# A change to a kernel

A Trainium2 kernel in raw Bass for eight cores. Each change is traced through the code before it is run; then its result is given, and at the end why.

## The inputs

From the reference program:

~~~python
D_MODEL = 1024
BATCH = 4
SEQ = 8192
DEPTH = 1
DEC_BATCH = 8
DEC_SEQ = 32
PAST_LEN = 4096
CHUNK = 64
D_MIX = D_MODEL
M_HEADS = 4
M_DIM = (D_MIX // 2) // M_HEADS
A_HEADS = 8
A_KV_HEADS = 2
A_GROUP = A_HEADS // A_KV_HEADS
A_DIM = (D_MIX // 2) // A_HEADS
WINDOW = 128
WIN_CHUNKS = WINDOW // CHUNK
D_FF = 4 * D_MODEL
EPS = 1e-6
M_W = M_HEADS * M_DIM
A_QW = A_HEADS * A_DIM
A_KW = A_KV_HEADS * A_DIM
SPLITS = (M_W, M_W, M_W, M_W, M_HEADS, M_HEADS, A_QW, A_KW, A_KW)
N_IN = sum(SPLITS)
def setup_inputs(seed: int = 0) -> dict:
    key = jax.random.key(seed)
    ks = jax.random.split(key, 24)
    f32 = jnp.float32
    wb = min(WINDOW, PAST_LEN)
    def nrm(k, shape, scale):
        return jax.random.normal(k, shape, f32) * scale
    b_i = nrm(ks[13], (DEPTH, M_HEADS), 0.1)
    b_f = jnp.linspace(3.0, 6.0, M_HEADS, dtype=f32)[None, :] + nrm(ks[14], (DEPTH, M_HEADS), 0.1)
    return {
        'x_prompt': nrm(ks[0], (BATCH, SEQ, D_MODEL), 1.0),
        'x_sample': nrm(ks[1], (DEC_BATCH, DEC_SEQ, D_MODEL), 1.0),
        'c_prompt': nrm(ks[2], (BATCH, D_MODEL), 1.0),
        'c_sample': nrm(ks[3], (DEC_BATCH, D_MODEL), 1.0),
        'cache_swa_k': nrm(ks[4], (DEPTH, DEC_BATCH, wb, A_KV_HEADS, A_DIM), 1.0),
        'cache_swa_v': nrm(ks[5], (DEPTH, DEC_BATCH, wb, A_KV_HEADS, A_DIM), 1.0),
        'state_mlstm_C': nrm(ks[6], (DEPTH, DEC_BATCH, M_HEADS, M_DIM, M_DIM), 0.1),
        'state_mlstm_n': nrm(ks[7], (DEPTH, DEC_BATCH, M_HEADS, M_DIM), 0.1),
        'state_mlstm_m': nrm(ks[8], (DEPTH, DEC_BATCH, M_HEADS), 1.0),
        'w_ada': nrm(ks[9], (DEPTH, D_MODEL, 6 * D_MODEL), 0.5 * D_MODEL ** -0.5),
        'b_ada': nrm(ks[10], (DEPTH, 6 * D_MODEL), 0.02),
        'g_norm1': 1.0 + nrm(ks[11], (DEPTH, D_MODEL), 0.02),
        'w_in': nrm(ks[12], (DEPTH, D_MODEL, N_IN), D_MODEL ** -0.5),
        'b_gates': jnp.concatenate([b_i, b_f], axis=-1),
        'g_q': 1.0 + nrm(ks[15], (DEPTH, A_DIM), 0.02),
        'g_k': 1.0 + nrm(ks[16], (DEPTH, A_DIM), 0.02),
        'sinks': nrm(ks[17], (DEPTH, A_HEADS), 0.5),
        'g_mlstm_out': 1.0 + nrm(ks[18], (DEPTH, M_HEADS, M_DIM), 0.02),
        'w_out': nrm(ks[19], (DEPTH, D_MIX, D_MODEL), D_MIX ** -0.5),
        'g_norm2': 1.0 + nrm(ks[20], (DEPTH, D_MODEL), 0.02),
        'w_up': nrm(ks[21], (DEPTH, D_MODEL, D_FF), D_MODEL ** -0.5),
        'w_down': nrm(ks[22], (DEPTH, D_FF, D_MODEL), D_FF ** -0.5),
    }
~~~

## The kernel

This version passes the check below. Parts that the changes do not touch are left out, as marked.

~~~python
import numpy as np
from contextlib import ExitStack
import concourse.bass as bass
import concourse.mybir as mybir
from concourse.bass_utils import run_bass_kernel_spmd
F32 = mybir.dt.float32
BF16 = mybir.dt.bfloat16
AF = mybir.ActivationFunctionType
ALU = mybir.AluOpType
AX = mybir.AxisListType
D = 1024
KC = 8
DFF = 4096
TS = 32
N_CORES = 8
EPS = 1e-6
TINY = 1e-36
KSCALE = float(128.0 ** -0.5)
# ... lines 19 to 24 stand in the diff
    NPT, NMT = NP // 512, NM // 512
    NBLK = 4 * NMT
    def din(name, shape, dt=F32):
        return nc.dram_tensor(name, list(shape), dt, kind="ExternalInput").ap()
# ... lines 29 to 45 stand in the diff
    onp_d = dout("onp", [128, 4]); omp_d = dout("omp", [4, 1])
# ... lines 47 to 50 left out
    with es:
        sems = {}
        def S(name):
            if name not in sems:
                sems[name] = es.enter_context(nc.semaphore(name))
            return sems[name]
        def sb(name, shape, dt):
# ... lines 58 to 74 stand in the diff
        xrs = sb("xrs", [128, KC, TS], F32)
# ... lines 76 to 80 left out
        hTp = [uT[:, 8 * i:8 * i + 8, :] for i in range(2)]
# ... lines 82 to 87 left out
        sqf = sb("sq", [128, KC * 128], F32)
        sq = sqf[:, :].rearrange("p (c t) -> p c t", t=128)
# ... lines 90 to 105 left out
        gz = sb("gz", [128, 4, 8], F32); lf = sb("lf", [128, 4, 4], F32)
        A12 = sb("A12", [128, 32], F32); G = sb("G", [128, 20], F32)
# ... lines 108 to 119 stand in the diff
        prev = lambda k: 4 if k == 0 else (k - 1) % 3
        ni = lambda k: k
        hTk = lambda k: hT[k % 2][:, :, 0:Tk(k)]
        tile_of = lambda k: (k - 1) // 4
        place = {}
# ... lines 125 to 133 left out
        def x1v(k):
            return xrs[:, :, :] if k == 0 else xb[k % 2][:, :, :]
# ... lines 136 to 167 left out
        def tensor_program(e):
# ... lines 169 to 200 left out
            def mod(j):
                e.wait_ge(S("ld_wa%d" % (j % 4)), 16 * (j // 4 + 1))
                pb = ring(("mod", j), "d_mod", j + 1)
                for q in range(4):
                    for kc in range(KC):
                        i = e.matmul(pb[:, q * 2:q * 2 + 2], lhsT=wa[j % 4][:, kc, q * 128:(q + 1) * 128], rhs=siluT[:, kc, :], start=(kc == 0), stop=(kc == KC - 1))
                i.then_inc(S("p_mod"), 1)
            def n1(i_, T):
                e.wait_ge(S("d_r1"), i_ + 1)
                pb = ring(("n1", i_), "a_rs1", 2 * i_ + 1)
                e.matmul(pb[:, 0:T], lhsT=ones_f[:, :], rhs=rs1[:, 0:T], start=True, stop=True).then_inc(S("p_n1"), 1)
            def n2(k):
                T = Tk(k)
                e.wait_ge(S("d_r2"), k + 1)
                pb = ring(("n2", k), "a_rs2", 2 * k + 1)
                e.matmul(pb[:, 0:T], lhsT=ones_f[:, :], rhs=rs2[:, 0:T], start=True, stop=True).then_inc(S("p_n2"), 1)
            def n1p(t):
                e.wait_ge(S("d_rp"), 4 * t + 4)
                e.matmul(ring(("n1p", t), "a_rsp", 2 * t + 1), lhsT=ones_f[:, :], rhs=rsp[t % 2], start=True, stop=True).then_inc(S("p_np"), 1)
            def pz(t):
                e.wait_ge(S("a_hgp"), t + 1)
# ... lines 222 to 230 stand in the diff
                e.wait_ge(S("d_vp"), 4 * t + 4)
                e.wait_ge(S("a_kp4"), 4 * t + 4)
                pp = ring2(("stp", t), "d_chp", 2 * t + 3)
                for h in range(4):
                    for b in range(4):
                        i = e.matmul(pp[:, h // 2, (h % 2) * 129:(h % 2 + 1) * 129], lhsT=Kp4[b][:, h * 128:(h + 1) * 128], rhs=vx4[b][:, h, :], start=(b == 0), stop=(b == 3))
                i.then_inc(S("p_stp"), 1)
# ... lines 238 to 247 stand in the diff
            def pgates_b(t):
                e.wait_ge(S("d_gtp"), 11 * t + 3)
                pp = pairs[place[("gtp", t)]]
# ... lines 251 to 253 left out
            def pgates_c(t):
                e.wait_ge(S("d_gtp"), 11 * t + 8)
                pp = pairs[place[("gtp", t)]]
                e.matmul(pp[:, 0, 256:264], lhsT=ones_f[0:4, :], rhs=RH[:, :], start=True, stop=True).then_inc(S("p_mbp"), 1)
            def aq(k):
                e.wait_ge(S("d_hg"), k + 1)
                tokmm(ring(("aq", k), "d_qn", k + 1), hTk(k), C_AQ, 512, Tk(k)).then_inc(S("p_aq"), 1)
            def qk(k, c0, key, rel, sem):
                T = Tk(k)
                pb = ring((key, k), rel, k + 1)
# ... lines 264 to 267 left out
            def vv(k):
                tokmm(ring(("v", k), "d_v", k + 1), hTk(k), C_V, 512, Tk(k)).then_inc(S("p_v"), 1)
            def oo(k):
                tokmm(ring(("o", k), "a_sg", 3 * k + 1), hTk(k), C_O, 512, Tk(k)).then_inc(S("p_o"), 1)
            def akvg(k):
                e.wait_ge(S("d_hg"), k + 1)
                rel = ("d_kn", 1 if k == 0 else 2) if k in (0, NBLK) else ("a_akv", 3 * (k + 1) + 3)
                tokmm(ring(("akv", k), rel[0], rel[1]), hTk(k), C_AK, 264, Tk(k)).then_inc(S("p_akv"), 1)
# ... lines 276 to 284 left out
            def gates_a(k):
                T = Tk(k)
                e.wait_ge(S("a_g"), 2 * k + 2)
                pb = ring(("gt", k), "d_gt", 10 * k + 10)
                e.matmul(pb[0:T, 0:4], lhsT=maskT[0:T, 0:T], rhs=lf[0:T, 0, :], start=True, stop=True)
                e.matmul(pb[0:4, 4:5], lhsT=lf[0:T, 0, :], rhs=ones_f[0:T, 0:1], start=True, stop=True).then_inc(S("p_nf"), 1)
            def gates_b(k):
                T = Tk(k)
                e.wait_ge(S("d_gt"), 10 * k + 3)
                e.transpose(out=bank(place[("gt", k)])[0:4, 128:128 + T], in_=A12[0:T, 0:4], identity=ident_f[0:T, 0:T]).then_inc(S("p_at"), 1)
            def gates_c(k):
                e.wait_ge(S("d_gt"), 10 * k + 8)
                e.matmul(bank(place[("gt", k)])[:, 256:264], lhsT=ones_f[0:4, :], rhs=RH[:, :], start=True, stop=True).then_inc(S("p_mb"), 1)
# ... lines 298 to 361 left out
            def mt(k):
# ... lines 363 to 366 left out
                for cc in range(KC):
                    src = qn if cc < 4 else mixB
                    i = e.transpose(out=pt[:, cc * 128:cc * 128 + T], in_=src[0:T, (cc % 4) * 128:(cc % 4 + 1) * 128], identity=ident_b[0:T, 0:T])
                i.then_inc(S("p_mt"), 1)
# ... lines 371 to 378 stand in the diff
                    for kc in range(KC):
                        i = e.matmul(pb[:, cc * 128:cc * 128 + T], lhsT=wout[:, kc, c * 128:(c + 1) * 128], rhs=mixT[:, kc, 0:T], start=(kc == 0), stop=(kc == KC - 1))
                i.then_inc(S("p_wo"), 1)
            pos = {}
            def ffn(k, x):
                u, groups = ffn_upto(k, x, pos)
                for kind, s in groups:
                    if kind == "up":
# ... lines 387 to 391 left out
                        pb = fring(("up", u, s), "a_re", 32 * u + s + 1)
# ... lines 393 to 395 left out
                    elif kind == "ups":
                        if s == 0:
                            e.wait_ge(S("d_h2s"), 1)
                        pb = fring(("ups", s), "a_us", s + 1)
# ... lines 400 to 403 left out
                    elif kind == "dn":
                        c, g = divmod(s, 4)
                        q = 16 * u + 8 + c
                        if g == 0:
                            e.wait_ge(S("ld_fs%d" % (q % 2)), 16 * (q // 2 + 1))
                            pb = fring(("dn", u, c), "d_y", 8 * u + c + 1)
                        if c == 0:
                            e.wait_ge(S("d_sq"), 32 * u + 8 * g + 8)
                        pb = bank(place[("dn", u, c)])
# ... lines 413 to 417 left out
                    else:
                        if s == 0:
                            e.wait_ge(S("d_us"), 8)
                        pb = fring(("dns", s), "d_ys", s + 1)
                        w = fs[s % 2].rearrange("p a b -> p (a b)").rearrange("p (j n) -> p j n", n=128)
                        for j in range(32):
                            i = e.matmul(pb[:, 0:TS], lhsT=w[:, j, :], rhs=uTs[:, j, :], start=(j == 0), stop=(j == 31))
# ... lines 425 to 436 stand in the diff
                if t > 0:
                    pstate(t - 1)
                for b in range(4):
# ... lines 440 to 445 stand in the diff
                        pgates_b(t)
                for b in range(4):
# ... lines 448 to 464 stand in the diff
                main = k <= NBLK
# ... lines 466 to 485 left out
                if main:
# ... lines 487 to 502 left out
                    num(k)
# ... lines 504 to 526 stand in the diff
                    ffn(k, 15)
                    gates_c(k + 1)
                ffn(k, 16)
        def scalar_program(e):
            last = {"sq": None}
# ... lines 532 to 536 left out
            def sq_free():
                if last["sq"] is not None:
                    e.wait_ge(S(last["sq"][0]), last["sq"][1])
            def sq1(i_, x, T):
                sq_free()
                act(sqf[:, 0:8 * T].rearrange("p (t c) -> p c t", c=KC), x, AF.Square, "a_sq1")
                last["sq"] = ("d_r1", i_ + 1)
# ... lines 544 to 595 left out
            def akv(k, pkey, sem, n, sl, T):
                e.wait_ge(S(sem), n)
                p = bank(place[pkey])
                act(vsw[sl][0:T, :, 0:64], p[0:T, 128:256].rearrange("p (k d) -> p k d", d=64), AF.Copy, "a_akv")
                e.wait_ge(S("p_kt"), k + 2)
                act(knb[0:T, :, :, :], p[0:T, 0:128].rearrange("p (k d) -> p k d", d=64).unsqueeze(2).to_broadcast([T, 2, 2, 64]), AF.Copy, "a_akv")
                act(knf[0:T, :], p[0:T, 0:128], AF.Square, "a_akv")
            def krs(k, sl, T):
                e.wait_ge(S("d_kr"), k + 2)
                act(rks[0:T, sl, :], rks[0:T, sl, :], AF.Ln, "a_krs", scale=1.0 / 64, bias=EPS)
                e.wait_ge(S("a_krs"), 2 * k + 3)
                act(rks[0:T, sl, :], rks[0:T, sl, :], AF.Exp, "a_krs", scale=-0.5)
            def kts(j, sl, T):
                e.wait_ge(S("p_kt"), j + 1)
                src = bank(place[("kt", j)]).bitcast(BF16)[:, 0:256].rearrange("p (k t) -> p k t", t=128)[:, :, 0:T]
                if j == 0:
                    act(kTs[sl][:, :, 0:T], src, AF.Copy, "a_kts")
                else:
                    act(kTs[sl][:, :, 0:T], src, AF.Identity, "a_kts", scale=gkp[:, 0:1])
            def gates_ln(k):
                T = Tk(k)
                e.wait_ge(S("d_gt"), 10 * k + 1)
                act(lf[0:T, 0, :], gz[0:T, 0, 4:8], AF.Exp, "a_g", scale=-1.0)
                e.wait_ge(S("a_g"), 2 * k + 1)
                act(lf[0:T, 0, :], lf[0:T, 0, :], AF.Ln, "a_g", bias=1.0)
            def gates_e(k):
                T = Tk(k)
                e.wait_ge(S("d_gt"), 10 * k + 10)
                act(E[k % 2][:, 0:12], G[:, 0:12], AF.Exp, "a_E")
# ... lines 625 to 674 left out
            def ssq(k):
# ... lines 676 to 678 left out
                pp = pairs[place[("num", k)]][0:T, :, 0:258].rearrange("p b (h v) -> p b h v", v=129)[:, :, :, 0:128]
# ... lines 680 to 688 left out
            def ffn(k, x):
                u, groups = ffn_upto(k, x, pos)
                for kind, s in groups:
# ... lines 692 to 697 left out
                    elif kind == "ups":
                        e.wait_ge(S("p_us"), s + 1)
                        act(uTs[:, 4 * s:4 * s + 4, :], bank(place[("ups", s)])[:, 0:4 * TS].rearrange("p (m t) -> p m t", t=TS), AF.Relu, "a_us")
# ... lines 701 to 710 stand in the diff
                pre_sq(1, b)
            for t in range(NPT):
                nxt, nxt2 = t + 1 < NPT, t + 2 < NPT
                if nxt:
                    pre_rs(t + 1)
                pre_g(t)
# ... lines 717 to 724 stand in the diff
                        pre_pass(t + 1, 2 * b, 2 * b + 2)
# ... lines 726 to 747 stand in the diff
                if main:
# ... lines 749 to 760 left out
                if k + 2 <= NBLK:
                    e.wait_ge(S("ld_xb%d" % (k % 2)), 16 * ((k + 2 + 1) // 2))
# ... lines 763 to 787 left out
                    fac(k)
# ... lines 789 to 796 stand in the diff
                ffn(k, 13)
                if k < NBLK:
                    krs(k + 1, slot(k + 1), 128)
                    kts(k + 3, slot(k + 1), 128)
                ffn(k, 14)
# ... lines 802 to 809 stand in the diff
                i = e.tensor_tensor(out=out, in0=a, in1=b, op=op)
                if sem is not None:
                    i.then_inc(S(sem), 1)
            def ts(out, a, s1, op, sem=None, s2=None, op1=None):
                i = e.tensor_scalar(out=out, in0=a, scalar1=s1, scalar2=s2, op0=op) if op1 is None else e.tensor_scalar(out=out, in0=a, scalar1=s1, scalar2=s2, op0=op, op1=op1)
                if sem is not None:
                    i.then_inc(S(sem), 1)
            def stt(out, a, s, b, op0, op1, sem=None):
                i = e.scalar_tensor_tensor(out=out, in0=a, scalar=s, in1=b, op0=op0, op1=op1)
                if sem is not None:
                    i.then_inc(S(sem), 1)
            def cp(out, a, sem=None):
                i = e.tensor_copy(out=out, in_=a)
                if sem is not None:
                    i.then_inc(S(sem), 1)
            def red(out, a, op, sem):
                e.tensor_reduce(out=out, in_=a, axis=AX.X, op=op).then_inc(S(sem), 1)
            def r1(i_, T):
                e.wait_ge(S("a_sq1"), i_ + 1)
                if i_ > 0:
                    e.wait_ge(S("d_h1"), i_)
                red(rs1[:, 0:T], sqf[:, 0:8 * T].rearrange("p (t c) -> p t c", c=KC), ALU.add, "d_r1")
            def h1(i_, x, dst, T):
                e.wait_ge(S("a_rs1"), 2 * i_ + 2)
                tt(dst, x, rs1[:, 0:T].unsqueeze(1).to_broadcast([128, KC, T]), ALU.mult, "d_h1")
# ... lines 835 to 842 left out
            def pre_r(t, b):
                e.wait_ge(S("a_sqp"), 4 * t + b + 1)
                if b == 0 and t >= 2:
                    e.wait_ge(S("d_hp"), 4 * t - 4)
                red(rsp[t % 2][:, b * 128:(b + 1) * 128], sqp[b % 2].rearrange("p (t c) -> p t c", c=KC), ALU.add, "d_rp")
            def pre_h(t, b):
                if b == 0:
                    e.wait_ge(S("a_rsp"), 2 * t + 2)
                    if t >= 2:
                        e.wait_ge(S("p_vp"), 4 * t - 4)
                tt(hTp[t % 2][:, :, b * 128:(b + 1) * 128], px(t, b), rsp[t % 2][:, b * 128:(b + 1) * 128].unsqueeze(1).to_broadcast([128, KC, 128]), ALU.mult, "d_hp")
# ... lines 854 to 901 left out
            def gates_z(k):
                T = Tk(k)
                e.wait_ge(S("p_akv"), k + 1)
                tt(gz[0:T, 0, :], bank(place[("akv", k)])[0:T, 256:264], bgb[0:T, :], ALU.add, "d_gt")
# ... lines 906 to 916 left out
            def gates_nf(k):
                T = Tk(k)
                e.wait_ge(S("p_nf"), k + 1)
                g = bank(place[("gt", k)])
                cp(A12[0:T, 4:8], g[0:T, 0:4], "d_gt")
                e.wait_ge(S("d_gt"), 10 * k + 2)
                tt(A12[0:T, 0:4], gz[0:T, 0, 0:4], A12[0:T, 4:8], ALU.add, "d_gt")
# ... lines 924 to 992 left out
            def den(k):
# ... lines 994 to 1005 left out
                e.wait_ge(S("d_ssr"), k + 1)
                stt(st2[0:T, 12:16], st2[0:T, 8:12], 128.0 * EPS, st2[0:T, 0:4], ALU.mult, ALU.add, "d_den")
            def mix(k):
# ... lines 1009 to 1011 left out
                pp = pairs[place[("num", k)]]
# ... lines 1013 to 1026 left out
            def x2(k, half):
                T = Tk(k)
# ... lines 1029 to 1044 stand in the diff
                if k > 0:
                    e.wait_ge(S("d_h2"), k)
# ... lines 1047 to 1066 left out
            def ffn(k, x):
                u, groups = ffn_upto(k, x, pos)
                for kind, s in groups:
# ... lines 1070 to 1075 left out
                    elif kind == "dn" and s % 4 == 3:
# ... lines 1077 to 1080 left out
                        if c == 0:
                            e.wait_ge(S("d_x2"), 2 * (4 * u + 4) + 2)
                        xv = xr[u % 2][:, c, :]
# ... lines 1084 to 1087 left out
            e.wait_ge(S("ld_c"), 16 * NCONST)
# ... lines 1089 to 1095 left out
            e.memset(mu[:], 0.0).then_inc(S("d_chp"), 1)
            e.wait_ge(S("a_sil"), 1)
            ts(sil_t[:], sil_t[:], 1.0, ALU.add, "d_sil")
            e.wait_ge(S("d_sil"), 1)
# ... lines 1100 to 1114 stand in the diff
            gammas(0, gn1T, 8)
            for b in range(4):
                pre_r(1, b)
            for t in range(NPT):
                nxt, nxt2 = t + 1 < NPT, t + 2 < NPT
                pre_z(t)
# ... lines 1121 to 1126 stand in the diff
                    pre_h(t + 1, 2)
                    pre_h(t + 1, 3)
                pre_nf(t)
                if nxt2:
                    pre_r(t + 2, 0)
                pre_m(t)
# ... lines 1133 to 1140 stand in the diff
                if nxt2:
                    pre_r(t + 2, 3)
# ... lines 1143 to 1168 stand in the diff
                end = 1 <= k <= NBLK + 1
# ... lines 1170 to 1212 left out
                if k == 0:
# ... lines 1214 to 1216 left out
                    cp(nvec[:], ChatS[:, :, 128], "d_nv")
# ... lines 1218 to 1228 stand in the diff
                    hg(k + 2)
                if k < NBLK:
                    kr(k + 1, 128, slot(k + 1))
# ... lines 1232 to 1250 stand in the diff
                ffn(k, 15)
# ... lines 1252 to 1256 left out
                if k == NBLK:
                    e.wait_ge(S("st_outs"), 48)
                    e.wait_ge(S("d_chat"), NBLK + 1)
                    cp(nvec[:], Chat[:, :, 128], "d_nv")
        def gpsimd_program(e):
            def load_wa(j):
                if j >= 4:
                    e.wait_ge(S("p_mod"), j - 3)
                e.dma_start(out=wa[j % 4][:], in_=wada_d[j]).then_inc(S("ld_wa%d" % (j % 4)), 16)
# ... lines 1266 to 1280 stand in the diff
                e.dma_start(out=wdn_s[i], in_=wdn_d[i]).then_inc(S(scr_sem(8 + i)), 16)
            e.dma_start(out=oks_d[0:128 - TS, :], in_=ck_d[TS:128, :]).then_inc(S("cc_out"), 16)
            e.dma_start(out=ovs_d[0:128 - TS, :], in_=cv_d[TS:128, :]).then_inc(S("cc_out"), 16)
            e.wait_ge(S("d_kn"), 1)
            e.dma_start(out=oks_d[128 - TS:128, :], in_=knS).then_inc(S("kv_outs"), 16)
            e.dma_start(out=ovs_d[128 - TS:128, :], in_=vfS).then_inc(S("kv_outs"), 16)
            e.wait_ge(S("d_chat"), 1)
            e.dma_start(out=oCs_d.rearrange("h d v -> d h v"), in_=ChatS[:, :, 0:128]).then_inc(S("st_outs"), 16)
            e.dma_start(out=oms_d, in_=muS[:]).then_inc(S("st_outs"), 16)
            e.wait_ge(S("d_nv"), 1)
            e.dma_start(out=ons_d, in_=nvec[:]).then_inc(S("st_outs"), 16)
            for u in range(NMT):
                if u == NMT - 1:
# ... lines 1294 to 1298 left out
                    e.dma_start(out=omp_d, in_=mu[:]).then_inc(S("st_outp"), 16)
                    e.dma_start(out=onp_d, in_=nvec[:]).then_inc(S("st_outp"), 16)
                for c in range(KC):
                    e.wait_ge(S("d_y"), 8 * u + c + 1)
                    e.dma_start(out=ym_d[u, c], in_=xr[u % 2][:, c, :]).then_inc(S("st_ya" if c < 4 else "st_yb"), 16)
# ... lines 1304 to 1306 left out
                if u + 2 < NMT:
                    e.wait_ge(S("st_ya"), 64 * (u + 1))
                    e.dma_start(out=xr[u % 2][:, 0:4, :], in_=xm_d[u + 2, :, 0:4, :]).then_inc(S("ld_xm%d" % (u % 2)), 16)
                    e.wait_ge(S("st_yb"), 64 * (u + 1))
                    e.dma_start(out=xr[u % 2][:, 4:8, :], in_=xm_d[u + 2, :, 4:8, :]).then_inc(S("ld_xm%d" % (u % 2)), 16)
# ... lines 1312 to 1316 left out
            e.wait_ge(S("kv_outp"), 32)
# ... lines 1318 to 1338 stand in the diff
                    e.wait_ge(S("p_mod"), 12)
# ... lines 1340 to 1343 left out
                if q >= 2:
                    nm, v = slab_free(q - 2)
# ... lines 1346 to 1357 stand in the diff
                e.dma_start(out=xr[t][:, 4:8, :], in_=xm_d[t, :, 4:8, :]).then_inc(S("ld_xr%d" % t), 16)
# ... lines 1359 to 1365 left out
        with nc.Block() as block:
            @block.tensor
            def _(e):
                tensor_program(e)
            @block.scalar
            def _(e):
                scalar_program(e)
            @block.vector
            def _(e):
                vector_program(e)
            @block.gpsimd
            def _(e):
# ... lines 1378 to 1383 left out
def _tables():
# ... lines 1385 to 1391 left out
    tA = np.zeros((128, 2, 4, 128), np.float32)
    tB = np.zeros((128, 2, 4, 128), np.float32)
# ... lines 1394 to 1398 left out
    maskT = (s <= t).astype(np.float32)
    return tA.reshape(128, 2, 512), tB.reshape(128, 2, 512), maskT
def _prep_inputs(inp, NM, NP, n_seq_halves=2):
    f = lambda a: np.ascontiguousarray(a, dtype=np.float32)
    xp = inp["x_prompt"]
    Bn, L, _ = xp.shape
    tA, tB, maskT = _tables()
    pc = lambda w: f(w.reshape(KC, 128, -1).transpose(1, 0, 2))
    xt = lambda x: f(x.reshape(-1, 512, KC, 128).transpose(0, 3, 2, 1))
# ... lines 1408 to 1426 stand in the diff
        bi, half = divmod(core, 2)
        m = dict(common)
        m["xm"] = xt(xp[bi, half * NM:(half + 1) * NM])
        if half == 0:
# ... lines 1431 to 1445 stand in the diff
    inp = {k: np.asarray(v) for k, v in inputs.items()}
    Bn, L, _ = inp["x_prompt"].shape
    NM = L // 2
    NP = NM
    key = (NM, NP)
    if key not in _PROG:
# ... lines 1452 to 1457 left out
    for core in range(N_CORES):
        bi, half = divmod(core, 2)
        y_p[bi, half * NM:(half + 1) * NM] = R[core]["ym"].transpose(0, 3, 1, 2).reshape(NM, D)
    y_s = np.stack([R[c]["ys"].transpose(2, 1, 0).reshape(TS, D) for c in range(N_CORES)], axis=0)
    last = [2 * b + 1 for b in range(Bn)]
# ... lines 1463 to 1474 left out
    return tuple(np.ascontiguousarray(o, dtype=np.float32) for o in outs)
~~~

## The check

Each version is built for the chip and then run in the instruction-level simulator with its race detector on. The run must end, and the outputs must be finite and agree with the reference within bounds. A version can fail by a data race, a semaphore race, a deadlock, NaN or inf, wrong values, a read of memory that it has not written, or a refusal by the build. The simulator fills memory that was never written with NaN and refuses most reads of bytes that still belong to an earlier tile. The race detector takes semaphore waits and drains, with what follows from them, as order. Queue order serves between TensorE's matmuls and transposes, except in the row-tile case below; on another engine it does not order a compute instruction's write after an earlier compute instruction's read, whatever the distance. It also counts as data races, when nothing orders them, two engines on one PSUM bank and 32-partition quadrant, reads included; two matmuls from different row tiles of one tiling mode into one bank and quadrant; and two Pool instructions in which different Q7 cores both read or both write the same 16 partitions, the cores being counted from each operand's start partition. A wait on an engine's compute instruction covers its earlier compute instructions. Most reads of SBUF or PSUM bytes last written under another tensor's name are refused, padding included.

## Change 1, to the kernel above

~~~diff
--- before.py
+++ after.py
@@ -19,6 +19,10 @@
 NA, NB_ = 1288, 1536
 C_K, C_V, C_AK, C_AV, C_G, C_Q, C_O, C_AQ = 0, 512, 1024, 1152, 1280, 1288, 1800, 2312
 NIN = NA + NB_
+CST = (("cT", 16), ("ident", 128), ("maskT", 128), ("flag", 1), ("b_adaT", 48), ("gn1T", 8), ("gn2T", 8), ("bg", 8), ("gq", 1), ("gk", 1),
+       ("gkt", 128), ("sinks", 8), ("gmo", 4), ("stm", 1), ("stnT", 4), ("w_g", 64))
+NCST = sum(n for _, n in CST)
+CAT = {nm: sum(n for _, n in CST[:i]) for i, (nm, _) in enumerate(CST)}
 def build_program(NM, NP):
     nc = bass.Bass("TRN2", target_bir_lowering=False)
     es = ExitStack()
@@ -29,17 +33,14 @@
     def dout(name, shape):
         return nc.dram_tensor(name, list(shape), F32, kind="ExternalOutput").ap()
     xm_d = din("xm", [NMT, 128, KC, 512]); xp_d = din("xp", [NPT, 128, KC, 512]); xs_d = din("xs", [128, KC, TS])
-    flag_d = din("flag", [128, 1])
-    cT_d = din("cT", [128, KC, 2])
-    wada_d = din("w_ada", [12, 128, KC, 512]); badaT_d = din("b_adaT", [128, 48])
-    gn1T_d = din("gn1T", [128, KC]); gn2T_d = din("gn2T", [128, KC])
-    wina_d = din("w_ina", [128, KC, NA]); winb_d = din("w_inb", [128, KC, NB_])
+    xmb_d = din("xmb", [NBLK, 128, KC * 128])
+    cst_d = din("cst", [128, NCST])
+    wada_d = din("w_ada", [12, 128, KC, 512])
+    wk_d = din("w_k", [128, KC, 512]); wv_d = din("w_v", [128, KC, 512]); wr_d = din("w_r", [128, KC, 264])
+    winb_d = din("w_inb", [128, KC, NB_])
     wout_d = din("w_out", [128, KC, D]); wup_d = din("w_up", [8, 128, KC, 512]); wdn_d = din("w_down", [8, 128, 32, 128])
-    bg_d = din("bg", [128, 8]); gq_d = din("gq", [128, 1]); gk_d = din("gk", [128, 1]); gkt_d = din("gkt", [128, 128])
-    sinks_d = din("sinks_b", [128, 8]); gmo_d = din("gmo", [128, 4])
     ck_d = din("ck", [128, 128]); cv_d = din("cv", [128, 128])
-    stC_d = din("stC", [4, 128, 128]); stnT_d = din("stnT", [128, 4]); stm_d = din("stm", [4, 1])
-    ident_d = din("ident", [128, 128]); maskT_d = din("maskT", [128, 128])
+    stC_d = din("stC", [4, 128, 128])
     tblA_d = din("tblA", [128, 2, 512]); tblB_d = din("tblB", [128, 2, 512])
     ym_d = dout("ym", [NMT, KC, 128, 512]); ys_d = dout("ys", [128, KC, TS])
     okp_d = dout("okp", [128, 128]); ovp_d = dout("ovp", [128, 128]); oCp_d = dout("oCp", [4, 128, 128])
@@ -58,17 +59,19 @@
             return es.enter_context(nc.sbuf_tensor("sb_" + name, list(shape), dt))
         pairs = [es.enter_context(nc.psum_tensor("psp%d" % i, [128, 2, 512], F32)) for i in range(4)]
         bank = lambda i: pairs[i // 2][:, i % 2, :]
-        ident_f = sb("ident_f", [128, 128], F32); ident_b = sb("ident_b", [128, 128], BF16)
-        maskT = sb("maskT", [128, 128], F32); ones_f = sb("ones_f", [128, 128], F32)
+        cst = sb("cst", [128, NCST], F32)
+        C = {nm: cst[:, CAT[nm]:CAT[nm] + n] for nm, n in CST}
+        ident_f, maskT, flag, badaT, gn1T, gn2T, bgb = C["ident"], C["maskT"], C["flag"], C["b_adaT"], C["gn1T"], C["gn2T"], C["bg"]
+        gq8, gkp, gkt, esink, gmo, nvec = C["gq"], C["gk"], C["gkt"], C["sinks"], C["gmo"], C["stnT"]
+        cT = C["cT"].rearrange("p (k r) -> p k r", r=2)
+        muS = C["stm"][0:4, :]
+        wg = sb("wg", [128, KC, 8], BF16)
+        ident_b = sb("ident_b", [128, 128], BF16)
+        ones_f = sb("ones_f", [128, 128], F32)
         tblA = sb("tblA", [128, 2, 512], BF16); tblB = sb("tblB", [128, 2, 512], BF16)
-        flag = sb("flag", [128, 1], F32)
-        cT = sb("cT", [128, KC, 2], F32); siluT = sb("siluT", [128, KC, 2], BF16); sil_t = sb("sil_t", [128, KC, 2], F32)
-        badaT = sb("badaT", [128, 48], F32); modT = sb("modT", [128, 48, 2], F32)
-        gn1T = sb("gn1T", [128, KC], F32); gn2T = sb("gn2T", [128, KC], F32)
+        siluT = sb("siluT", [128, KC, 2], BF16); sil_t = sb("sil_t", [128, KC, 2], F32)
+        modT = sb("modT", [128, 48, 2], F32)
         gam = sb("gam", [128, 2, 2, KC], F32)
-        bgb = sb("bgb", [128, 8], F32)
-        gq8 = sb("gq8", [128, 1], F32); gkp = sb("gkp", [128, 1], F32); gkt = sb("gkt", [128, 128], F32)
-        esink = sb("esink", [128, 8], F32); gmo = sb("gmo", [128, 4], F32)
         win = sb("win", [128, KC, NIN], BF16); wout = sb("wout", [128, KC, D], BF16)
         xr = [sb("xr%d" % i, [128, KC, 512], F32) for i in range(2)]
         xb = [sb("xb%d" % i, [128, KC, 128], F32) for i in range(2)]
@@ -108,12 +111,11 @@
         E = [sb("E%d" % i, [128, 20], F32) for i in range(2)]
         MB = sb("MB", [128, 8], F32)
         bm = sb("bm", [4, 1], F32); M4 = sb("M4", [4, 1], F32); RH = sb("RH", [4, 8], F32)
-        mu = sb("mu", [4, 1], F32); muS = sb("muS", [4, 1], F32)
-        sqp = [sqf[:, :], xb[1][:, :, :].rearrange("p c t -> p (c t)")]
+        mu = sb("mu", [4, 1], F32)
+        sqp = [sqf[:, :], wout[:, 0:2, :].rearrange("p a b -> p (a b)").bitcast(F32)]
         rsp = [PmA[:, 2 * i:2 * i + 2, :].rearrange("p a b -> p (a b)").bitcast(F32) for i in range(2)]
-        nvec = sb("nvec", [128, 4], F32)
         sta = sb("sta", [128, 8], F32); st2 = sb("st2", [128, 16], F32); st3 = sb("st3", [128, 8], F32)
-        NCONST = 15
+        NCONST = 1
         Tk = lambda k: TS if k == 0 else 128
         rr = lambda k: 1 if k == 0 else 0
         slot = lambda k: 3 if k == 0 else k % 3
@@ -222,9 +224,11 @@
                 pb = ring(("z", t), "d_gtp", 11 * t + 1)
                 for b in range(4):
                     for kc in range(KC):
-                        i = e.matmul(pb[:, b * 8:b * 8 + 8], lhsT=hTp[t % 2][:, kc, b * 128:(b + 1) * 128], rhs=win[:, kc, C_G:C_G + 8], start=(kc == 0), stop=(kc == KC - 1))
+                        i = e.matmul(pb[:, b * 8:b * 8 + 8], lhsT=hTp[t % 2][:, kc, b * 128:(b + 1) * 128], rhs=wg[:, kc, :], start=(kc == 0), stop=(kc == KC - 1))
                 i.then_inc(S("p_z"), 1)
             def pkv(t, b, c0, key, rel, sem):
+                if t == 0 and b == 0:
+                    e.wait_ge(S("ld_wk" if key == "pk" else "ld_wv"), 16)
                 pb = ring((key, t, b), rel, 4 * t + b + 1)
                 tokmm(pb, hTp[t % 2][:, :, b * 128:(b + 1) * 128], c0, 512, 128).then_inc(S(sem), 1)
             def pstate(t):
@@ -238,10 +242,9 @@
             def pgates_a(t):
                 e.wait_ge(S("a_gp"), 2 * t + 2)
                 pp = ring2(("gtp", t), "d_gtp", 11 * t + 9)
-                for b in range(4):
-                    e.matmul(pp[:, 0, 4 * b:4 * b + 4], lhsT=maskT[:, :], rhs=lf[:, b, :], start=True, stop=(b == 0))
-                    for c in range(b):
-                        e.matmul(pp[:, 0, 4 * b:4 * b + 4], lhsT=ones_f[:, :], rhs=lf[:, c, :], start=False, stop=(c == b - 1))
+                e.matmul(pp[:, 0, 0:16], lhsT=maskT[:, :], rhs=lf[:, :, :], start=True, stop=False)
+                for d in range(1, 4):
+                    e.matmul(pp[:, 0, 4 * d:16], lhsT=ones_f[:, :], rhs=lf[:, 0:4 - d, :], start=False, stop=(d == 3))
                 for b in range(4):
                     i = e.matmul(pp[0:4, 0, 16:17], lhsT=lf[:, b, :], rhs=ones_f[:, 0:1], start=(b == 0), stop=(b == 3))
                 i.then_inc(S("p_nfp"), 1)
@@ -371,8 +374,6 @@
             def wo(k, half):
                 T = Tk(k)
                 e.wait_ge(S("a_mt"), k + 1)
-                if k == 1:
-                    e.wait_ge(S("d_fold"), 1)
                 pb = ring(("wo", k, half), "d_x2", 2 * k + half + 1)
                 for cc in range(4):
                     c = 4 * half + cc
@@ -425,12 +426,14 @@
                         i.then_inc(S("p_ds"), 1)
             e.wait_ge(S("ld_c"), 16 * NCONST)
             e.wait_ge(S("d_sil"), 3)
+            for j in range(2):
+                mod(j)
             n1p(0)
-            for j in range(4):
+            for j in range(2, 4):
                 mod(j)
             for t in range(NPT):
                 if t == 0:
-                    e.wait_ge(S("ld_wina"), 16)
+                    e.wait_ge(S("d_wg"), 1)
                 if t + 1 < NPT:
                     n1p(t + 1)
                 pz(t)
@@ -440,25 +443,28 @@
                     pkv(t, b, C_K, "pk", "a_kp4", "p_kp4")
                     if b == 3:
                         pgates_c(t)
+                        if t == NPT - 1:
+                            n1(ni(0), TS)
                     if b == 1:
                         pgates_a(t)
                     if b == 2:
                         pgates_b(t)
                 for b in range(4):
                     pkv(t, b, C_V, "pv4", "d_vp", "p_vp")
+                    if b == 1 and t == NPT - 1:
+                        n1(ni(1), 128)
                 for j in MODS.get(t, []):
                     mod(j)
+            e.wait_ge(S("ld_wr"), 16)
+            akvg(0)
+            gates_a(0)
             pstate(NPT - 1)
             tokmm(ring(("pkv", 0), "a_akv", 3), hTp[(NPT - 1) % 2][:, :, 384:512], C_AK, 256, 128).then_inc(S("p_pkv"), 1)
             kt(0, 128)
+            gates_b(0)
             kt(1, 128)
-            n1(ni(0), TS)
-            n1(ni(1), 128)
-            akvg(0)
-            gates_a(0)
+            gates_c(0)
             kt(2, TS)
-            gates_b(0)
-            gates_c(0)
             ring_state["pool"] = list(range(2, 8))
             ring_state["at"] = 0
             for k in range(NBLK + 6):
@@ -504,23 +510,18 @@
                     ffn(k, 10)
                     lg(k, 3)
                 ffn(k, 11)
-                if k == 1:
-                    e.wait_ge(S("d_dg"), KC)
-                    pp = ring2(("ga1",), "d_fold", 1)
-                    for c in range(KC):
-                        i = e.matmul(pp[:, c // 4, (c % 4) * 128:(c % 4 + 1) * 128], lhsT=ones_f[:, :], rhs=sq[:, c, :], start=True, stop=True)
-                    i.then_inc(S("p_ga1"), 1)
                 if k < NBLK:
                     akvg(k + 1)
                 if 1 <= k <= NBLK + 1:
                     n2(k - 1)
                 ffn(k, 12)
+                if k < NBLK:
+                    gates_a(k + 1)
                 if main:
                     pv(k, 0)
                     pv(k, 1)
                 ffn(k, 13)
                 if k < NBLK:
-                    gates_a(k + 1)
                     kt(k + 3, 128)
                     ffn(k, 14)
                     gates_b(k + 1)
@@ -701,10 +702,10 @@
             e.wait_ge(S("ld_c"), 16 * NCONST)
             act(sil_t[:], cT[:], AF.Exp, "a_sil", scale=-1.0)
             act(esink[:], esink[:], AF.Exp, "a_sil")
+            for b in range(4):
+                pre_sq(0, b)
             e.wait_ge(S("ld_ck"), 32)
             act(knb[:, :, :, :], knf[:, :].rearrange("p (k d) -> p k d", d=64).unsqueeze(2).to_broadcast([128, 2, 2, 64]), AF.Copy, "a_ckb")
-            for b in range(4):
-                pre_sq(0, b)
             pre_rs(0)
             pre_pass(0, 0, KC)
             for b in range(4):
@@ -717,8 +718,14 @@
                 if nxt2:
                     pre_sq(t + 2, 0)
                     pre_sq(t + 2, 1)
+                if not nxt:
+                    e.wait_ge(S("ld_xs"), 16)
+                    sq1(ni(0), x1v(0), TS)
                 for b in range(4):
                     pre_k(t, b)
+                    if b == 1 and not nxt:
+                        e.wait_ge(S("ld_xb1"), 16)
+                        sq1(ni(1), x1v(1), 128)
                     if b == 3:
                         pre_e(t)
                     if nxt:
@@ -726,22 +733,18 @@
                 if nxt2:
                     pre_sq(t + 2, 2)
                     pre_sq(t + 2, 3)
-            kts(0, 4, 128)
-            akv(-1, ("pkv", 0), "p_pkv", 1, 0, 128)
-            kts(1, 0, 128)
-            krs(-1, 0, 128)
-            e.wait_ge(S("ld_xs"), 16)
-            sq1(ni(0), x1v(0), TS)
             rstd1(ni(0), TS)
-            e.wait_ge(S("ld_xb1"), 16)
-            sq1(ni(1), x1v(1), 128)
             rstd1(ni(1), 128)
             e.wait_ge(S("d_gt"), 1)
+            gates_ln(0)
+            akv(-1, ("pkv", 0), "p_pkv", 1, 0, 128)
+            krs(-1, 0, 128)
+            kts(0, 4, 128)
+            kts(1, 0, 128)
             akv(0, ("akv", 0), "p_akv", 1, 3, TS)
-            gates_ln(0)
+            gates_e(0)
             krs(0, 3, TS)
             kts(2, 3, TS)
-            gates_e(0)
             for k in range(NBLK + 6):
                 main = k <= NBLK
                 end = 1 <= k <= NBLK + 1
@@ -789,8 +792,8 @@
                 ffn(k, 11)
                 if k < NBLK:
                     e.wait_ge(S("d_gt"), 10 * (k + 1) + 1)
+                    gates_ln(k + 1)
                     akv(k + 1, ("akv", k + 1), "p_akv", k + 2, slot(k + 1), 128)
-                    gates_ln(k + 1)
                 if end:
                     rstd2(k - 1)
                 ffn(k, 12)
@@ -802,8 +805,6 @@
                 ffn(k, 15)
                 if k < NBLK:
                     gates_e(k + 1)
-                if k == 1:
-                    last["sq"] = ("p_ga1", 1)
                 ffn(k, 16)
         def vector_program(e):
             def tt(out, a, b, op, sem=None):
@@ -1029,16 +1030,13 @@
                 e.wait_ge(S("p_wo"), 2 * k + half + 1)
                 pb = bank(place[("wo", k, half)]).rearrange("p (c t) -> p c t", t=128)[:, :, 0:T]
                 xv = x2v(k)[:, 4 * half:4 * half + 4, :]
-                if k == 0:
-                    for c in range(4):
-                        stt(xv[:, c, :], pb[:, c, :], modT[:, 16 + 4 * half + c, 1:2], xv[:, c, :], ALU.mult, ALU.add, "d_x2" if c == 3 else None)
-                else:
-                    if half == 0 and (k - 1) % 4 == 0:
-                        if tile_of(k) < 2:
-                            e.wait_ge(S("ld_xr%d" % tile_of(k)), 16 * (NPT // 2) + 32)
-                        else:
-                            e.wait_ge(S("ld_xm%d" % (tile_of(k) % 2)), 32 * (tile_of(k) // 2))
-                    tt(xv, xv, pb, ALU.add, "d_x2")
+                if k > 0 and half == 0 and (k - 1) % 4 == 0:
+                    if tile_of(k) < 2:
+                        e.wait_ge(S("ld_xr%d" % tile_of(k)), 16 * (NPT // 2) + 32)
+                    else:
+                        e.wait_ge(S("ld_xm%d" % (tile_of(k) % 2)), 32 * (tile_of(k) // 2))
+                for c in range(4):
+                    stt(xv[:, c, :], pb[:, c, :], modT[:, 16 + 4 * half + c, rr(k):rr(k) + 1], xv[:, c, :], ALU.mult, ALU.add, "d_x2" if c == 3 else None)
             def r2(k):
                 T = Tk(k)
                 e.wait_ge(S("a_sq2"), k + 1)
@@ -1100,15 +1098,16 @@
             e.reciprocal(out=sil_t[:], in_=sil_t[:]).then_inc(S("d_sil"), 1)
             e.wait_ge(S("d_sil"), 2)
             tt(siluT[:], sil_t[:], cT[:], ALU.mult, "d_sil")
+            cp(wg[:, :, :].rearrange("p k g -> p (k g)"), C["w_g"], "d_wg")
+            for b in range(4):
+                pre_r(0, b)
+            for b in range(4):
+                pre_h(0, b)
             e.wait_ge(S("ld_ck"), 32)
             e.wait_ge(S("d_chp"), 1)
             cp(vsw[4][:, :, 0:64], vf[:, :].rearrange("p (k d) -> p k d", d=64), "d_vs")
             e.wait_ge(S("ld_st"), 16)
             cp(ChatS[:, :, 128], nvec[:], "d_n0")
-            for b in range(4):
-                pre_r(0, b)
-            for b in range(4):
-                pre_h(0, b)
             for j in range(4):
                 mod_add(j)
             e.wait_ge(S("d_mod"), 4)
@@ -1121,6 +1120,8 @@
                 if nxt:
                     pre_h(t + 1, 0)
                     pre_h(t + 1, 1)
+                if not nxt:
+                    r1(ni(0), TS)
                 if t > 0:
                     pre_chat(t - 1)
                 if nxt:
@@ -1133,8 +1134,15 @@
                 if nxt2:
                     pre_r(t + 2, 1)
                 pre_g(t)
+                if not nxt:
+                    e.wait_ge(S("ld_xs"), 16)
+                    h1(ni(0), x1v(0), hTk(0), TS)
+                    hg(0)
+                    r1(ni(1), 128)
                 pre_v(t, 0)
                 pre_v(t, 1)
+                if not nxt:
+                    h1(ni(1), x1v(1), hTk(1), 128)
                 if nxt2:
                     pre_r(t + 2, 2)
                 pre_v(t, 2)
@@ -1143,26 +1151,20 @@
                 pre_v(t, 3)
                 for j in MODS.get(t, []):
                     mod_add(j)
+            gates_z(0)
             pre_chat(NPT - 1)
+            gates_nf(0)
             kr(-1, 128, 0)
             e.wait_ge(S("d_chp"), 2 * NPT + 1)
             ts(Chat[:], Chat[:], flag[:, 0:1], ALU.mult, "d_flag")
+            gates_m(0)
             ts(mu[:], mu[:], flag[0:4, 0:1], ALU.mult, "d_flag")
             e.wait_ge(S("a_akv"), 1)
             ts(vsw[0][:], vsw[0][:], flag[:, 0:1], ALU.mult, "d_flag")
-            r1(ni(0), TS)
-            e.wait_ge(S("ld_xs"), 16)
-            h1(ni(0), x1v(0), hTk(0), TS)
-            hg(0)
-            r1(ni(1), 128)
-            h1(ni(1), x1v(1), hTk(1), 128)
-            hg(1)
-            gates_z(0)
-            gates_nf(0)
-            gates_m(0)
             gates_g(0)
             kr(0, TS, 3)
             kv_keep(0, TS, 3)
+            hg(1)
             e.wait_ge(S("d_flag"), 3)
             for k in range(NBLK + 6):
                 main = k <= NBLK
@@ -1218,11 +1220,6 @@
                     e.wait_ge(S("ld_wout"), 16)
                     for h in range(4):
                         ts(wout[:, h, :], wout[:, h, :], gmo[:, h:h + 1], ALU.mult, "d_wout" if h == 3 else None)
-                if k == 1:
-                    e.wait_ge(S("d_r2"), 1)
-                    e.wait_ge(S("d_ssr"), 2)
-                    for c in range(KC):
-                        ts(sq[:, c, :], ident_f[:, :], modT[:, 16 + c, 0:1], ALU.mult, "d_dg")
                 if k < NBLK:
                     gates_z(k + 1)
                 if k + 2 <= NBLK:
@@ -1232,19 +1229,13 @@
                 if end:
                     h2(k - 1)
                 ffn(k, 12)
+                if k < NBLK:
+                    gates_nf(k + 1)
                 if main:
                     pvn(k)
                     if k == 2:
                         e.memset(vsw[0][:, :, 64:65], 1.0)
-                if k == 1:
-                    e.wait_ge(S("p_ga1"), 1)
-                    pp = pairs[place[("ga1",)]]
-                    for kc in range(KC):
-                        for n in range(2):
-                            tt(wout[:, kc, n * 512:(n + 1) * 512], wout[:, kc, n * 512:(n + 1) * 512], pp[:, n, :], ALU.mult, "d_fold" if (kc, n) == (KC - 1, 1) else None)
                 ffn(k, 13)
-                if k < NBLK:
-                    gates_nf(k + 1)
                 ffn(k, 14)
                 if k < NBLK:
                     gates_m(k + 1)
@@ -1266,15 +1257,18 @@
             e.wait_ge(S("ld_c"), 16 * NCONST)
             for j in range(4):
                 load_wa(j)
-            e.dma_start(out=win[:, :, 0:NA], in_=wina_d).then_inc(S("ld_wina"), 16)
+            e.dma_start(out=win[:, :, C_K:C_K + 512], in_=wk_d).then_inc(S("ld_wk"), 16)
+            e.dma_start(out=win[:, :, C_V:C_V + 512], in_=wv_d).then_inc(S("ld_wv"), 16)
             for j in range(4, 8):
                 load_wa(j)
+            e.dma_start(out=win[:, :, C_AK:NA], in_=wr_d).then_inc(S("ld_wr"), 16)
             e.dma_start(out=win[:, :, NA:NIN], in_=winb_d).then_inc(S("ld_winb"), 16)
-            e.dma_start(out=wout[:], in_=wout_d).then_inc(S("ld_wout"), 16)
             e.dma_start(out=tblA[:], in_=tblA_d).then_inc(S("ld_tbl"), 16)
             e.dma_start(out=tblB[:], in_=tblB_d).then_inc(S("ld_tbl"), 16)
             for j in range(8, 12):
                 load_wa(j)
+            e.wait_ge(S("d_rp"), 4 * NPT)
+            e.dma_start(out=wout[:], in_=wout_d).then_inc(S("ld_wout"), 16)
             for i in range(8):
                 e.dma_start(out=wup_s[i], in_=wup_d[i]).then_inc(S(scr_sem(i)), 16)
             for i in range(8):
@@ -1318,21 +1312,18 @@
             e.wait_ge(S("st_outs"), 48)
             e.wait_ge(S("st_outp"), 48)
         def sync_program(e):
-            for dst, src in ((cT, cT_d), (ident_f, ident_d), (maskT, maskT_d), (flag, flag_d), (badaT, badaT_d), (gn1T, gn1T_d), (gn2T, gn2T_d),
-                             (bgb, bg_d), (gq8, gq_d), (gkp, gk_d), (gkt, gkt_d), (esink, sinks_d), (gmo, gmo_d), (muS, stm_d), (nvec, stnT_d)):
-                e.dma_start(out=dst[:], in_=src).then_inc(S("ld_c"), 16)
+            e.dma_start(out=cst[:], in_=cst_d).then_inc(S("ld_c"), 16)
             e.dma_start(out=xr[0][:], in_=xp_d[0]).then_inc(S("ld_xr0"), 16)
+            e.wait_ge(S("p_mod"), 3)
+            e.dma_start(out=xr[1][:], in_=xp_d[1]).then_inc(S("ld_xr1"), 16)
             e.dma_start(out=knf[:], in_=ck_d).then_inc(S("ld_ck"), 16)
             e.dma_start(out=vf[:], in_=cv_d).then_inc(S("ld_ck"), 16)
             e.dma_start(out=ChatS[:, :, 0:128], in_=stC_d.rearrange("h d v -> d h v")).then_inc(S("ld_st"), 16)
             e.dma_start(out=xrs[:], in_=xs_d).then_inc(S("ld_xs"), 16)
-            e.wait_ge(S("p_mod"), 4)
-            e.dma_start(out=xr[1][:], in_=xp_d[1]).then_inc(S("ld_xr1"), 16)
             def load_xb(k):
                 if k >= 3:
                     e.wait_ge(S("d_h1"), ni(k - 2) + 1)
-                b = (k - 1) % 4
-                e.dma_start(out=xb[k % 2][:], in_=xm_d[tile_of(k), :, :, b * 128:(b + 1) * 128]).then_inc(S("ld_xb%d" % (k % 2)), 16)
+                e.dma_start(out=xb[k % 2][:], in_=xmb_d[k - 1].rearrange("p (c t) -> p c t", t=128)).then_inc(S("ld_xb%d" % (k % 2)), 16)
             def load_slab(q):
                 u, i = divmod(q, 16)
                 if q == 0:
@@ -1346,12 +1337,14 @@
                     e.wait_ge(S(nm), v)
                 src = wup_s[i] if i < 8 else wdn_s[i - 8].rearrange("p j n -> p (j n)").rearrange("p (a b) -> p a b", b=512)
                 e.dma_start(out=fs[q % 2][:], in_=src).then_inc(S("ld_fs%d" % (q % 2)), 16)
-            for t in range(2, NPT):
+            for t in range(2, NPT + 1):
+                if t == min(3, NPT):
+                    load_xb(1)
+                    load_xb(2)
+                if t == NPT:
+                    break
                 e.wait_ge(S("d_hp"), 4 * (t - 2) + 4)
                 e.dma_start(out=xr[t % 2][:], in_=xp_d[t]).then_inc(S("ld_xr%d" % (t % 2)), 16)
-            e.wait_ge(S("d_rp"), 4 * NPT)
-            load_xb(1)
-            load_xb(2)
             for t in range(min(2, NMT)):
                 e.wait_ge(S("d_hp"), 4 * (NPT - 2 + t) + 4)
                 e.dma_start(out=xr[t][:, 0:4, :], in_=xm_d[t, :, 0:4, :]).then_inc(S("ld_xr%d" % t), 16)
@@ -1408,19 +1401,20 @@
     w_in = inp["w_in"][0]
     wq, wk, wv, wo_, wi, wf, waq, wak, wav = np.split(w_in, [512, 1024, 1536, 2048, 2052, 2056, 2568, 2696], axis=1)
     common = {
-        "w_ada": f(inp["w_ada"][0].reshape(KC, 128, 12, 512).transpose(2, 1, 0, 3)), "b_adaT": f(inp["b_ada"][0].reshape(48, 128).T),
-        "gn1T": f(inp["g_norm1"][0].reshape(KC, 128).T), "gn2T": f(inp["g_norm2"][0].reshape(KC, 128).T),
-        "w_ina": pc(np.concatenate([wk, wv, wak, wav, wi, wf], axis=1)), "w_inb": pc(np.concatenate([wq, wo_, waq], axis=1)),
+        "w_ada": f(inp["w_ada"][0].reshape(KC, 128, 12, 512).transpose(2, 1, 0, 3)),
+        "w_k": pc(wk), "w_v": pc(wv), "w_r": pc(np.concatenate([wak, wav, wi, wf], axis=1)), "w_inb": pc(np.concatenate([wq, wo_, waq], axis=1)),
         "w_out": pc(inp["w_out"][0]),
         "w_up": f(inp["w_up"][0].reshape(KC, 128, 8, 512).transpose(2, 1, 0, 3)),
         "w_down": f(inp["w_down"][0].reshape(32, 128, 8, 128).transpose(2, 1, 0, 3)),
-        "bg": f(np.tile(inp["b_gates"][0].reshape(1, 8), (128, 1))),
-        "gq": f(np.tile(inp["g_q"][0], 2).reshape(128, 1)),
-        "gk": f(np.tile(inp["g_k"][0], 2).reshape(128, 1)),
-        "gkt": f(np.tile(inp["g_k"][0][None, :], (128, 2))),
-        "sinks_b": f(np.tile(inp["sinks"][0][None, :], (128, 1))),
-        "gmo": f(inp["g_mlstm_out"][0].T),
-        "ident": np.eye(128, dtype=np.float32), "maskT": maskT, "tblA": tA, "tblB": tB,
+        "tblA": tA, "tblB": tB,
+    }
+    shared = {
+        "ident": np.eye(128), "maskT": maskT, "b_adaT": inp["b_ada"][0].reshape(48, 128).T,
+        "gn1T": inp["g_norm1"][0].reshape(KC, 128).T, "gn2T": inp["g_norm2"][0].reshape(KC, 128).T,
+        "bg": np.tile(inp["b_gates"][0].reshape(1, 8), (128, 1)), "gq": np.tile(inp["g_q"][0], 2).reshape(128, 1),
+        "gk": np.tile(inp["g_k"][0], 2).reshape(128, 1), "gkt": np.tile(inp["g_k"][0][None, :], (128, 2)),
+        "sinks": np.tile(inp["sinks"][0][None, :], (128, 1)), "gmo": inp["g_mlstm_out"][0].T,
+        "w_g": pc(np.concatenate([wi, wf], axis=1)).reshape(128, 64),
     }
     maps = []
     for core in range(N_CORES):
@@ -1431,15 +1425,15 @@
             m["xp"] = np.zeros((NP // 512, 128, KC, 512), np.float32)
         else:
             m["xp"] = xt(xp[bi, 0:NP])
-        m["flag"] = np.full((128, 1), float(half), np.float32)
+        m["xmb"] = f(xp[bi, half * NM:(half + 1) * NM].reshape(-1, 128, KC, 128).transpose(0, 3, 2, 1)).reshape(-1, 128, KC * 128)
         m["xs"] = f(inp["x_sample"][core].reshape(TS, KC, 128).transpose(2, 1, 0))
         c2 = np.stack([inp["c_prompt"][bi], inp["c_sample"][core]], axis=0)
-        m["cT"] = f(c2.reshape(2, KC, 128).transpose(2, 1, 0))
+        own = {"flag": np.full((128, 1), float(half)), "cT": c2.reshape(2, KC, 128).transpose(2, 1, 0).reshape(128, 16),
+               "stnT": inp["state_mlstm_n"][0, core].T, "stm": np.concatenate([inp["state_mlstm_m"][0, core].reshape(4, 1), np.zeros((124, 1))], axis=0)}
+        m["cst"] = f(np.concatenate([own[nm] if nm in own else shared[nm] for nm, _ in CST], axis=1))
         m["ck"] = f(inp["cache_swa_k"][0, core].reshape(128, 128))
         m["cv"] = f(inp["cache_swa_v"][0, core].reshape(128, 128))
         m["stC"] = f(inp["state_mlstm_C"][0, core])
-        m["stnT"] = f(inp["state_mlstm_n"][0, core].T)
-        m["stm"] = f(inp["state_mlstm_m"][0, core].reshape(4, 1))
         maps.append(m)
     return maps
 def kernel(**inputs):
~~~

### Trace

**Step 1. Inventory, in diff order.**
- CST/NCST/CAT: a packed table of constants. `din` changes add `xmb`, `cst`, `w_k`, `w_v`, `w_r`.
- SBUF: one `cst` tensor with slices for ident_f, maskT, flag, nvec, muS and others; new `wg`. `sqp[1]` moves from `xb[1]` to `wout[:, 0:2, :]`. NCONST becomes 1.
- Tensor: pz reads `wg`; pkv waits `ld_wk`/`ld_wv`; pgates_a becomes 4 wide matmuls. wo loses `d_fold`; mod/n1p are reordered. n1(0) and n1(1) move into t = NPT-1; akvg(0) and gates_a(0) precede pstate. The ga1 block goes; gates_a(k+1) moves before pv.
- Scalar: pre_sq(0) precedes the `ld_ck` wait; sq1(0), sq1(1) enter the last t; the prologue and gates_ln/akv are reordered.
- Vector: x2 uses stt with a gate; `d_wg` is added; r1/h1 and hg(0) move into the last t; the dg and fold blocks go; gates_nf moves up.
- Gpsimd: win arrives in four DMAs; wout waits `d_rp`. Sync: one cst DMA, xr[1] after `p_mod` 3, xb loads earlier. Host packing follows.

**Step 2. Packed constants.** Widths sum to 16+128+128+1+48+8+8+8+1+1+128+8+4+1+4+64 = 556 fp32, or 2224 bytes. The host concatenates `for nm, _ in CST`, so the order matches CAT. cT is (128, KC, 2) flattened to 16, viewed as `(k r)` with r=2. stm is padded to 128 rows and read at `[0:4, :]`. The replaced tensors held 1968 bytes; with wg, growth is about 384 bytes. Each slice starts on a 4-byte boundary at partition 0. One DMA gives 16, equal to `16 * NCONST`, which is the wait shown on tensor, scalar, vector and gpsimd.

**Step 3. sqp[1] in wout.** Two rows of 1024 bf16 make 4096 bytes, or 1024 fp32: the KC*128 needed. Could the wout DMA overwrite live squares? Gpsimd issues it after `e.wait_ge(S("d_rp"), 4 * NPT)` = 32, the last pre_r, whose read follows the ACT write. The name is wout throughout, and the DMA rewrites the whole tensor.

**Step 4. Weight splits.** The three first-part DMAs cover columns 0–511, 512–1023 and 1024–1287. K and V uses at t=0, b=0 wait their own semaphore. The first C_AK use is akvg(0), after `e.wait_ge(S("ld_wr"), 16)`. pz reads wg after `d_wg`, which the cp from `C["w_g"]` raises.

**Step 5. pgates_a.** Block b receives mask·lf[b]; pass d adds ones·lf[0:4-d] into columns 4d:16, hence lf[b-d]. For b=3 that is lf[2], lf[1], lf[0]: the old sum. The first matmul clears and writes 0:16, so later ones accumulate. The 16:17 group clears bits only after the sums are finished; the Trainium skill's PSUM page says that such a clear leaves data, and that `last_mm` behaves as flag 0. So `stop=True` on columns 12:16 alone does no harm on the chip. The rhs is [128,4,4] against a 16-wide output; element counts agree (16, 12, 8, 4).

**Step 6. Start-up deadlock?** Sync now holds ck, st and xs behind `p_mod` ≥ 3. PE runs mod(0), mod(1), n1p(0), mod(2). n1p(0) needs `d_rp` 4, hence pre_sq(0) and pre_r(0). Both now stand before the `ld_ck` waits on scalar and vector, and need only xr[0], issued earlier. So p_mod reaches 3; then `ld_ck` fires, pre_rs(0) runs, and pre_h(0) gets its a_rsp 2. No cycle.

**Step 7. Last prepass trip, t=7.** Scalar: pre_g(7), sq1(0) into sqf. Is sqf still being read by pre_r(7,2)? pre_rs(7), issued in trip 6, consumes n1p(7), which waited `d_rp` 32. Its own wait is unprinted but must meet that result. Vector: r1(0) raises d_r1 to 1; sq1(1) waits for that through `last["sq"]`. PE n1(0) follows pgates_c(7), which needs pre_m; vector reaches it without h1. Scalar finishes pre_k and pre_e, then rstd1(0). Vector h1(0) waits a_rs1 2, and pre_g(7), which pre_e needs, is issued before h1. Then r1(1) raises d_r1 to 2; PE n1(1) follows V b=1; pre_v(0) and pre_v(1) need those V matmuls; h1(1) waits a_rs1 4, after rstd1(1). The chain ends.

**Step 8. Prologue.** PE akvg(0) needs d_hg 1, set in t=7. gates_z(0) waits p_akv 1, giving d_gt 1, gates_ln(0), then gates_a(0). Only then come pstate(7), pre_chat(7) and gates_nf(0). kr(-1) needs akv(-1), which needs pkv and kt(0), both issued without waiting on kr. gates_b(0) needs d_gt 3 from gates_nf, ahead of kr(-1). kt(1), gates_c(0), gates_g(0), akv(0), kr(0), kt(2) then follow without a backward wait.

WAR on gz: pgates_c waited d_gtp 11t+8, and p_akv comes later on PE. WAR on lf: p_akv follows the pgates_a reads. WAR on A12: a_g 2 comes after pre_e, so p_nf covers pre_g's read.

**Step 9. Ring banks.** akv(0) and gt(0) are now held across stp(7), pkv, kt(0), kt(1), kt(2). Could one be taken again before its release? The ring's code is left out. On a cyclic eight-bank ring the stretch is eight allocations, nine with a pair skip; only kt(2) could then meet akv(0)'s bank, released by d_kn 1. kv_keep(0) needs kr and krs, and nothing printed makes it wait on kt(2). In the main loop gt(k+1) now spans pv(k,0), pv(k,1) and kt in a six-bank pool; one bank per pv fits. pv's body is not printed, so this remains a residual risk.

**Step 10. Fold removed.** The gate at `modT[:, 16 + 4 * half + c, rr(k):rr(k) + 1]` multiplies wo's output per channel, equal to scaling wout's columns. in0 is PSUM and in1 is SBUF, so there is one PSUM tensor input. d_x2 still rises once per half. The producers of d_dg, p_ga1 and d_fold go along with their printed waits, and `last["sq"]` no longer names p_ga1. The gmo scaling and d_wout stay; their consumer wait is unprinted.

**Step 11. xb loads.** range(2, 9): t=3 issues load_xb(1) and load_xb(2), and t=8 breaks. sqp no longer uses xb[1], so the old d_rp wait is unnecessary for it. load_xb(3) still waits d_h1. `xmb` is (32, 128, 1024), laid out p, c, t as the destination reads it. h1(1) is ordered after ld_xb1 through a_sq1.

**Step 12. Main-loop moves.** gates_ln(k+1) precedes akv(k+1); gates_a waits a_g 2k+4, which now comes earlier. Vector gates_z(k+1) is still before it, gates_nf waits p_nf, and gates_b keeps its d_gt 10(k+1)+3.

**Step 13. Weighing.** No printed line yields a race, stall or wrong number. The riskiest new access is the wout bytes used as squares, closed by the `d_rp` 4*NPT wait. Early hT writes (any aliasing of hT is unprinted) and ring occupancy are the residual doubts; a deadlock would be the likeliest failure. The forecast is a pass.

Verdict before the run: it passes the check (chance of passing: 77 in 100).

### Result

The version passed the check. It also gave the right result on a Trainium2 chip.

## Why change 1 passed

A near version deadlocked:

~~~text
DeadlockException: Deadlock detected!
simulate(): machine quiescent with 5 timeline(s) still parked — deadlock:
  Core 0: DVE waits for an instruction of its own.
  Core 0: DVE is stuck at I-19654 (EventSemaphore, just before kernel.py:826): d_h1 (Sem222) is 0 and must be >= 1. DVE I-19672 (TensorTensor, kernel.py:810) would add 1, but comes 18 instructions after this wait, on the same engine; 32 more instructions would add to it.
[cut]
~~~

From that version to this one:

~~~diff
--- before.py
+++ after.py
@@ -446,5 +446,4 @@
                         if t == NPT - 1:
                             n1(ni(0), TS)
-                            n1(ni(1), 128)
                     if b == 1:
                         pgates_a(t)
@@ -453,4 +452,6 @@
                 for b in range(4):
                     pkv(t, b, C_V, "pv4", "d_vp", "p_vp")
+                    if b == 1 and t == NPT - 1:
+                        n1(ni(1), 128)
                 for j in MODS.get(t, []):
                     mod(j)
@@ -460,6 +461,6 @@
             pstate(NPT - 1)
             tokmm(ring(("pkv", 0), "a_akv", 3), hTp[(NPT - 1) % 2][:, :, 384:512], C_AK, 256, 128).then_inc(S("p_pkv"), 1)
+            kt(0, 128)
             gates_b(0)
-            kt(0, 128)
             kt(1, 128)
             gates_c(0)
@@ -1128,6 +1129,4 @@
                     pre_h(t + 1, 3)
                 pre_nf(t)
-                if not nxt:
-                    r1(ni(1), 128)
                 if nxt2:
                     pre_r(t + 2, 0)
@@ -1140,4 +1139,5 @@
                     h1(ni(0), x1v(0), hTk(0), TS)
                     hg(0)
+                    r1(ni(1), 128)
                 pre_v(t, 0)
                 pre_v(t, 1)
@@ -1154,6 +1154,6 @@
             gates_z(0)
             pre_chat(NPT - 1)
+            gates_nf(0)
             kr(-1, 128, 0)
-            gates_nf(0)
             e.wait_ge(S("d_chp"), 2 * NPT + 1)
             ts(Chat[:], Chat[:], flag[:, 0:1], ALU.mult, "d_flag")
~~~

The change moves the norms of blocks 0 and 1 into the last prepass trip, and the easiest break there is the shared `rs1`. Vector `r1(i_, T)` overwrites `rs1` only after `if i_ > 0: e.wait_ge(S("d_h1"), i_)`, so `r1(ni(1), 128)` needs `d_h1` ≥ 1. The only early producer is `h1(ni(0), ...)`, issued on the same in-order engine. In the passing version `r1(ni(1), 128)` stands after `h1(ni(0), ...)` and `hg(0)`.

The near version issued it right after `pre_nf(t)`, ahead of that h1. Its message says so directly: DVE "waits for an instruction of its own", `d_h1` is 0, and I-19672, the TensorTensor that would add 1, comes 18 instructions after the wait at I-19654. The rule comes from the code and the message: a wait holds everything behind it in its engine's stream.

A second cycle likely stood in the near version, though its run stopped earlier (not run). Tensor held `gates_b(0)`, waiting `d_gt` 3, before `kt(0, 128)`. Scalar `akv(-1)` waits `p_kt` 1, and vector had `kr(-1)` before `gates_nf(0)`, which raises `d_gt` to 3. The passing version puts `kt(0, 128)` and `gates_nf(0)` first. That `kr(-1)` waits on akv is left out of the listing.

The trace in hindsight. The forecast was right. Step 7 decided it: it runs h1(0), then "r1(1) raises d_r1 to 2", the order that holds. It never quotes the `d_h1` wait that makes the order necessary, so the deciding guard is only implied. Step 8 traces the `gates_nf`, `kr(-1)`, `kt(0)` order correctly.



Step 13 names the wout squares as the riskiest access; the near run points instead to the order within the last prepass trip, a deadlock, which step 13 did call the likeliest kind of failure. The pass settles, for this build, step 9's ring doubt and step 13's doubt on early hT writes. Step 7's pre_rs wait, step 8's kr and kt bodies, step 9's ring and pv, and step 10's `d_wout` consumer rested on left-out lines.

To carry over. When work that shares a single buffer is moved earlier in an engine's stream, check that each moved wait, such as `r1`'s `d_h1`, has its producer ahead of it on that same engine, and then repeat this across the engines.
